# Engine and DMA-queue reassignment in the GDN small-block inverse and the diff-attention rotary step of the even mixer

A Trainium2 kernel in Tile, reviewed for correctness before it was run.

## The reference

~~~python
import math
import jax, jax.numpy as jnp
from jax import lax
import numpy as np
D_MODEL = 1024
BATCH = 1
SEQ = 512
DEPTH = 2
GDN_HEADS = 4
GDN_HEAD_DIM = 128
CONV_WIDTH = 4
GDN_CHUNK = 64
DIFF_HEADS = 4
DIFF_QK_DIM = 64
DIFF_V_DIM = 2 * DIFF_QK_DIM
FOX_HEADS = 8
FOX_HEAD_DIM = D_MODEL // FOX_HEADS
D_FF = 4 * D_MODEL
PLE_DIM = 256
ROPE_THETA = 10000.0
Q_BLOCK = 128
EPS = 1e-6
NEG_INF = -1e30
N_EVEN = (DEPTH + 1) // 2
N_ODD = DEPTH // 2
GDN_QK = GDN_HEADS * GDN_HEAD_DIM
GDN_V = GDN_HEADS * GDN_HEAD_DIM
DIFF_Q = DIFF_HEADS * 2 * DIFF_QK_DIM
DIFF_V = DIFF_HEADS * DIFF_V_DIM
EVEN_SPLITS = [3 * GDN_QK, GDN_V, GDN_HEADS, GDN_HEADS, DIFF_Q, DIFF_Q, DIFF_V]
EVEN_IN = sum(EVEN_SPLITS)
EVEN_MIX = GDN_V + DIFF_V
ODD_MIX = FOX_HEADS * FOX_HEAD_DIM
ODD_SPLITS = [ODD_MIX, ODD_MIX, ODD_MIX, ODD_MIX, FOX_HEADS]
ODD_IN = sum(ODD_SPLITS)
kernel_name = 'hybrid_gdn_diffattn_fox_trunk'
def split_cols(t, sizes):
    offs = np.concatenate([[0], np.cumsum(sizes)]).tolist()
    return [t[..., offs[i]:offs[i + 1]] for i in range(len(sizes))]
def rms_norm(x, w):
    xf = x.astype(jnp.float32)
    y = xf * lax.rsqrt(jnp.mean(xf * xf, axis=-1, keepdims=True) + EPS)
    return (y * w.astype(jnp.float32)).astype(x.dtype)
def l2_norm(x):
    return x * lax.rsqrt(jnp.sum(x * x, axis=-1, keepdims=True) + EPS)
def rope_tables(positions, dim):
    inv_freq = ROPE_THETA ** (-jnp.arange(0, dim, 2, dtype=jnp.float32) / dim)
    ang = positions.astype(jnp.float32)[..., None] * inv_freq
    return jnp.cos(ang), jnp.sin(ang)
def apply_rope(x, cos, sin):
    shape = cos.shape[:2] + (1,) * (x.ndim - 3) + cos.shape[2:]
    c, s = cos.reshape(shape), sin.reshape(shape)
    x1, x2 = jnp.split(x.astype(jnp.float32), 2, axis=-1)
    return jnp.concatenate([x1 * c - x2 * s, x2 * c + x1 * s], axis=-1)
def causal_conv(x, w):
    K = w.shape[0]
    T = x.shape[1]
    xp = jnp.pad(x, ((0, 0), (K - 1, 0), (0, 0)))
    return sum(xp[:, i:i + T] * w[i] for i in range(K))
def causal_mask(start, T):
    return (start + jnp.arange(Q_BLOCK))[:, None] >= jnp.arange(T)[None, :]
def block_starts(T):
    return jnp.arange(T // Q_BLOCK) * Q_BLOCK
def gated_delta_rule(q, k, v, g, beta):
    B, H, T, dk = q.shape
    dv = v.shape[-1]
    C = GDN_CHUNK
    N = T // C
    chunk = lambda t: t.reshape(B, H, N, C, *t.shape[3:])
    q = chunk(q * dk ** -0.5)
    k = chunk(k)
    v = chunk(v)
    beta = chunk(beta)
    gc = jnp.cumsum(chunk(g), axis=-1)
    incl = jnp.tril(jnp.ones((C, C), dtype=bool))
    strict = jnp.tril(jnp.ones((C, C), dtype=bool), -1)
    decay = jnp.where(incl, jnp.exp(jnp.where(incl, gc[..., :, None] - gc[..., None, :], 0.0)), 0.0)
    kb = k * beta[..., None]
    kk = jnp.einsum('bhncd,bhnsd->bhncs', kb, k) * decay
    a_mat = jnp.where(strict, kk, 0.0) + jnp.eye(C, dtype=kk.dtype)
    rhs = jnp.concatenate([v * beta[..., None], kb * jnp.exp(gc)[..., None]], axis=-1)
    sol = lax.linalg.triangular_solve(a_mat, rhs, left_side=True, lower=True, unit_diagonal=True)
    u, w = sol[..., :dv], sol[..., dv:]
    qk = jnp.where(incl, jnp.einsum('bhncd,bhnsd->bhncs', q, k) * decay, 0.0)
    q_dec = q * jnp.exp(gc)[..., None]
    k_dec = k * jnp.exp(gc[..., -1:] - gc)[..., None]
    g_last = jnp.exp(gc[..., -1])
    def step(S, xs):
        qd, kd, uc, wc, qkc, gl = xs
        v_new = uc - jnp.einsum('bhcd,bhde->bhce', wc, S)
        o = jnp.einsum('bhcd,bhde->bhce', qd, S) + jnp.einsum('bhcs,bhse->bhce', qkc, v_new)
        S = S * gl[..., None, None] + jnp.einsum('bhcd,bhce->bhde', kd, v_new)
        return S, o
    xs = tuple(jnp.moveaxis(t, 2, 0) for t in (q_dec, k_dec, u, w, qk, g_last))
    S0 = jnp.zeros((B, H, dk, dv), jnp.float32)
    _, o = lax.scan(step, S0, xs)
    return jnp.moveaxis(o, 0, 2).reshape(B, H, T, dv)
def diff_attention(q, k, v, lam):
    B, T, H, _, d = q.shape
    dv = v.shape[-1]
    qh = q.transpose(0, 2, 3, 1, 4).astype(jnp.float32) * d ** -0.5
    kh = k.transpose(0, 2, 3, 1, 4).astype(jnp.float32)
    vh = v.transpose(0, 2, 1, 3).astype(jnp.float32)
    def block(start):
        qb = lax.dynamic_slice_in_dim(qh, start, Q_BLOCK, axis=3)
        s = jnp.einsum('bhmqd,bhmkd->bhmqk', qb, kh)
        a = jax.nn.softmax(jnp.where(causal_mask(start, T), s, NEG_INF), axis=-1)
        a = a[:, :, 0] - lam * a[:, :, 1]
        return jnp.einsum('bhqk,bhkd->bhqd', a, vh)
    o = lax.map(block, block_starts(T))
    return o.transpose(1, 0, 3, 2, 4).reshape(B, T, H, dv)
def even_mixer(h, cos, sin, w_in, conv_w, a_log, dt_bias, gdn_norm_w,
               lam_q1, lam_k1, lam_q2, lam_k2, diff_norm_w, w_out, lambda_init):
    B, T, _ = h.shape
    qkv_a, z_a, b_a, a_a, q_b, k_b, v_b = split_cols(h @ w_in, EVEN_SPLITS)
    qkv_a = jax.nn.silu(causal_conv(qkv_a, conv_w))
    q_a, k_a, v_a = split_cols(qkv_a, [GDN_QK, GDN_QK, GDN_V])
    to_heads = lambda t: t.reshape(B, T, GDN_HEADS, GDN_HEAD_DIM).transpose(0, 2, 1, 3).astype(jnp.float32)
    q_a = l2_norm(to_heads(q_a))
    k_a = l2_norm(to_heads(k_a))
    v_a = to_heads(v_a)
    beta = jax.nn.sigmoid(b_a.astype(jnp.float32)).transpose(0, 2, 1)
    g = (-jnp.exp(a_log.astype(jnp.float32))
         * jax.nn.softplus(a_a.astype(jnp.float32) + dt_bias.astype(jnp.float32))).transpose(0, 2, 1)
    o_a = gated_delta_rule(q_a, k_a, v_a, g, beta).transpose(0, 2, 1, 3)
    z = z_a.reshape(B, T, GDN_HEADS, GDN_HEAD_DIM).astype(jnp.float32)
    o_a = rms_norm(o_a, gdn_norm_w) * jax.nn.silu(z)
    q_b = apply_rope(q_b.reshape(B, T, DIFF_HEADS, 2, DIFF_QK_DIM), cos, sin)
    k_b = apply_rope(k_b.reshape(B, T, DIFF_HEADS, 2, DIFF_QK_DIM), cos, sin)
    v_b = v_b.reshape(B, T, DIFF_HEADS, DIFF_V_DIM)
    lam = (jnp.exp(jnp.sum(lam_q1.astype(jnp.float32) * lam_k1.astype(jnp.float32)))
           - jnp.exp(jnp.sum(lam_q2.astype(jnp.float32) * lam_k2.astype(jnp.float32))) + lambda_init)
    o_b = diff_attention(q_b, k_b, v_b, lam)
    o_b = rms_norm(o_b, diff_norm_w) * (1.0 - lambda_init)
    o = jnp.concatenate([o_a.reshape(B, T, GDN_V), o_b.reshape(B, T, DIFF_V)], axis=-1)
    return o.astype(h.dtype) @ w_out
def fox_mixer(h, w_in, b_forget, w_out):
    B, T, _ = h.shape
    q, k, v, gate, f = split_cols(h @ w_in, ODD_SPLITS)
    heads = lambda t: t.reshape(B, T, FOX_HEADS, FOX_HEAD_DIM).transpose(0, 2, 1, 3).astype(jnp.float32)
    qh = heads(q) * FOX_HEAD_DIM ** -0.5
    kh = heads(k)
    vh = heads(v)
    log_f = jax.nn.log_sigmoid(f.astype(jnp.float32) + b_forget.astype(jnp.float32))
    cum = jnp.cumsum(log_f, axis=1).transpose(0, 2, 1)
    def block(start):
        qb = lax.dynamic_slice_in_dim(qh, start, Q_BLOCK, axis=2)
        cb = lax.dynamic_slice_in_dim(cum, start, Q_BLOCK, axis=2)
        s = jnp.einsum('bhqd,bhkd->bhqk', qb, kh) + cb[..., :, None] - cum[:, :, None, :]
        a = jax.nn.softmax(jnp.where(causal_mask(start, T), s, NEG_INF), axis=-1)
        return jnp.einsum('bhqk,bhkd->bhqd', a, vh)
    o = lax.map(block, block_starts(T))
    o = o.transpose(1, 0, 3, 2, 4).reshape(B, T, ODD_MIX)
    o = o * jax.nn.sigmoid(gate.astype(jnp.float32))
    return o.astype(h.dtype) @ w_out
def setup_inputs(seed: int = 0) -> dict:
    key = jax.random.key(seed)
    ks = jax.random.split(key, 32)
    nrm = lambda k, shape, scale: jax.random.normal(k, shape, jnp.float32) * scale
    gain = lambda k, shape: 1.0 + 0.02 * jax.random.normal(k, shape, jnp.float32)
    dt = jnp.exp(jax.random.uniform(ks[7], (N_EVEN, GDN_HEADS), jnp.float32,
                                    math.log(0.001), math.log(0.1)))
    res_scale = (2.0 * DEPTH) ** -0.5
    return {
        'x': nrm(ks[0], (BATCH, SEQ, D_MODEL), 1.0),
        'p': nrm(ks[1], (DEPTH, BATCH, SEQ, PLE_DIM), 1.0),
        'positions': jnp.broadcast_to(jnp.arange(SEQ, dtype=jnp.int32), (BATCH, SEQ)),
        'norm_mix': gain(ks[2], (DEPTH, D_MODEL)),
        'norm_mlp': gain(ks[3], (DEPTH, D_MODEL)),
        'norm_final': gain(ks[4], (D_MODEL,)),
        'w_in_even': nrm(ks[5], (N_EVEN, D_MODEL, EVEN_IN), D_MODEL ** -0.5),
        'conv_w': nrm(ks[6], (N_EVEN, CONV_WIDTH, 3 * GDN_QK), CONV_WIDTH ** -0.5),
        'a_log': jnp.log(jax.random.uniform(ks[8], (N_EVEN, GDN_HEADS), jnp.float32, 1.0, 16.0)),
        'dt_bias': dt + jnp.log(-jnp.expm1(-dt)),
        'gdn_norm': gain(ks[9], (N_EVEN, GDN_HEAD_DIM)),
        'lam_q1': nrm(ks[10], (N_EVEN, DIFF_QK_DIM), 0.1),
        'lam_k1': nrm(ks[11], (N_EVEN, DIFF_QK_DIM), 0.1),
        'lam_q2': nrm(ks[12], (N_EVEN, DIFF_QK_DIM), 0.1),
        'lam_k2': nrm(ks[13], (N_EVEN, DIFF_QK_DIM), 0.1),
        'diff_norm': gain(ks[14], (N_EVEN, DIFF_V_DIM)),
        'w_out_even': nrm(ks[15], (N_EVEN, EVEN_MIX, D_MODEL), EVEN_MIX ** -0.5 * res_scale),
        'w_in_odd': nrm(ks[16], (N_ODD, D_MODEL, ODD_IN), D_MODEL ** -0.5),
        'b_forget': jax.random.uniform(ks[17], (N_ODD, FOX_HEADS), jnp.float32, 1.0, 4.0),
        'w_out_odd': nrm(ks[18], (N_ODD, ODD_MIX, D_MODEL), ODD_MIX ** -0.5 * res_scale),
        'w_mlp_up': nrm(ks[19], (DEPTH, D_MODEL, D_FF), D_MODEL ** -0.5),
        'w_mlp_down': nrm(ks[20], (DEPTH, D_FF, D_MODEL), D_FF ** -0.5 * res_scale),
        'w_ple_proj': nrm(ks[21], (DEPTH, PLE_DIM, D_MODEL), PLE_DIM ** -0.5 * res_scale),
        'w_ple_gate': nrm(ks[22], (DEPTH, D_MODEL, D_MODEL), D_MODEL ** -0.5),
    }
def reference(x, p, positions, norm_mix, norm_mlp, norm_final, w_in_even, conv_w, a_log, dt_bias,
              gdn_norm, lam_q1, lam_k1, lam_q2, lam_k2, diff_norm, w_out_even, w_in_odd, b_forget,
              w_out_odd, w_mlp_up, w_mlp_down, w_ple_proj, w_ple_gate):
    cos, sin = rope_tables(positions, DIFF_QK_DIM)
    for i in range(DEPTH):
        j = i // 2
        h = rms_norm(x, norm_mix[i])
        if i % 2 == 0:
            lambda_init = 0.8 - 0.6 * math.exp(-0.3 * i)
            y = even_mixer(h, cos, sin, w_in_even[j], conv_w[j], a_log[j], dt_bias[j], gdn_norm[j],
                           lam_q1[j], lam_k1[j], lam_q2[j], lam_k2[j], diff_norm[j], w_out_even[j],
                           lambda_init)
        else:
            y = fox_mixer(h, w_in_odd[j], b_forget[j], w_out_odd[j])
        x = x + y
        h = rms_norm(x, norm_mlp[i])
        x = x + jnp.square(jax.nn.relu(h @ w_mlp_up[i])) @ w_mlp_down[i]
        x = x + (p[i] @ w_ple_proj[i]) * jax.nn.sigmoid(x @ w_ple_gate[i])
    return rms_norm(x, norm_final)
_first_inputs = setup_inputs
def setup_inputs(seed=0):
    import zlib
    import numpy as np
    out = dict(_first_inputs(seed))
    spreads = {}
    factors = {'norm_mix': 4.271,
     'norm_mlp': 3.871,
     'norm_final': 2.874,
     'gdn_norm': 8.0,
     'lam_q1': 8.0,
     'lam_q2': 2.836,
     'diff_norm': 8.0,
     'b_forget': 3.984}
    for name, (base, spread) in spreads.items():
        noise = np.random.default_rng([zlib.crc32(name.encode()), seed]).standard_normal(out[name].shape)
        drawn = base * np.exp(spread * noise) if base else spread * noise
        out[name] = __import__('jax').numpy.asarray(drawn.astype(out[name].dtype))
    for name, factor in factors.items():
        out[name] = (out[name] * factor).astype(out[name].dtype)
    return out
_drawn_inputs = setup_inputs
def setup_inputs(seed=0):
    import zlib
    import numpy as np
    out = dict(_drawn_inputs(seed))
    spreads = {}
    factors = {'norm_final': 23.262,
     'lam_q1': 64.0,
     'lam_q2': 42.344,
     'diff_norm': 22.778,
     'b_forget': 21.76,
     'norm_mlp': 4.329,
     'gdn_norm': 5.598,
     'lam_k2': 8.0,
     'w_ple_gate': 29.312,
     'p': 8.0,
     'w_in_odd': 7.225,
     'w_out_odd': 7.248,
     'w_ple_proj': 8.0}
    for name, (base, spread) in spreads.items():
        noise = np.random.default_rng([zlib.crc32(name.encode()), seed]).standard_normal(out[name].shape)
        drawn = base * np.exp(spread * noise) if base else spread * noise
        out[name] = __import__('jax').numpy.asarray(drawn.astype(out[name].dtype))
    for name, factor in factors.items():
        out[name] = (out[name] * factor).astype(out[name].dtype)
    return out
~~~

## The kernel before

This version passed the check below.

Parts that the change does not touch are left out, as marked.

~~~python
import math
from contextlib import ExitStack
import numpy as np
import concourse.bass as bass
import concourse.tile as tile
from concourse import mybir
from concourse._compat import with_exitstack
F32 = mybir.dt.float32
F32R = mybir.dt.float32r
I32 = mybir.dt.int32
AF = mybir.ActivationFunctionType
ALU = mybir.AluOpType
AX = mybir.AxisListType
PSUM = bass.MemoryType.PSUM
P = 128
T = 512
NT = T // P
D = 1024
KT = D // P
FF = 4096
HA = 4
HB = 4
HC = 8
EPS = 1e-6
BIG = 3.0e38
FMAX = float(np.finfo(np.float32).max)
ROOT_MAX = 1.8446742e19
NEG = -1e30
LAMBDA_INIT = 0.8 - 0.6 * math.exp(-0.3 * 0)
C_Q, C_K, C_V, C_Z, C_BA, C_QB, C_KB, C_VB = 0, 512, 1024, 1536, 2048, 2056, 2568, 3080
R_MIX, R_MLP, R_CONV, R_GDN, R_DIFF, R_ALL = 0, 16, 32, 80, 81, 82
BASE = 16
LEVELS = [16, 32, 64]
C_SEL, C_EYE, C_INV, N_COL = 0, HC, HC + BASE, HC + BASE + 32
TWO_PI = 2.0 * math.pi
def constants():
# ... lines 37 to 39 left out
    blocks = {"ident": row == col, "le": row <= col, "gt": row > col}
    blocks["minus_base"] = row // BASE == col // BASE
    for b in LEVELS[:-1]:
        blocks[f"mu{b}"] = (row // b % 2 == 0) & (col // b == row // b + 1)
# ... lines 44 to 49 left out
    for h in range(HC):
        cols[h:104:32, C_SEL + h] = 1
    cols[r, C_EYE + r % BASE] = -1
    parts.append(cols)
    return names, np.ascontiguousarray(np.concatenate(parts, axis=1), dtype=f)
CONST_NAMES, CONST = constants()
N_MASK = len(CONST_NAMES)
N_GEN = 3
MM = 3
LAT_A, LAT_B = 1.55, 1.7
W_G, W_B, W_T, W_V, W_Q = 10.0, 22.5, 20.0, 6.0, 3.6
Z_B, DSTEP = 3, 3.47
ORDER = "a0 a1 w0 v0 v1 b0 b1 a2 a3 w2 b2 b3"
ABREAST = 2
N_SP = 10
N_ST = 5
SRAW, SWHL, SA = 8, 3, 4
ORDER_MID, ORDER_END = (1, 5, 6, 7, 3, 4, 2), (1, 2, 5, 6, 3, 7, 4)
N_HL = 8
N_WARM = 15
# ... lines 70 to 79 left out
def trunk(ctx: ExitStack, tc: tile.TileContext, I, cst, out):
    nc = tc.nc
    V, S, G, PE = nc.vector, nc.scalar, nc.gpsimd, Tensor(tc)
    cp = ctx.enter_context(tc.tile_pool(name="cp", bufs=1))
    smp = ctx.enter_context(tc.tile_pool(name="smp", bufs=10))
    rawp = ctx.enter_context(tc.tile_pool(name="rawp", bufs=3))
    whp = ctx.enter_context(tc.tile_pool(name="whp", bufs=3))
    hlp = ctx.enter_context(tc.tile_pool(name="hlp", bufs=N_HL))
    actp = ctx.enter_context(tc.tile_pool(name="actp", bufs=2))
    pmm = ctx.enter_context(tc.tile_pool(name="pmm", bufs=MM, space=PSUM))
    pax = ctx.enter_context(tc.tile_pool(name="pax", bufs=1, space=PSUM))
    def acc():
        return pmm.tile([P, T], F32, tag="mm", name="mm")
    def aux():
        return pax.tile([P, T], F32, tag="ax", name="ax", bufs=2)
    def aux2():
        return pax.tile([P, T], F32, tag="ax2", name="ax2", bufs=6 - MM)
    def hl():
        t = hlp.tile([P, 2, T], F32R, tag="hl", name="hl")
        return t[:, 0, :], t[:, 1, :]
    def hl32():
        return hlp.tile([P, 2, T], F32, tag="hl", name="hl32")
    def spare(dtype):
        return pools["x"].tile([P, 2, T], dtype, tag="spare", name="spare", bufs=2)
    def new_act():
        halves = [actp.tile([P, 4, 2, T], F32R, tag="act", name="act") for _ in range(2)]
        return [(halves[k // 4][:, k % 4, 0, :], halves[k // 4][:, k % 4, 1, :]) for k in range(KT)], halves
    def small(w, name):
        return smp.tile([P, w], F32, tag=f"sm{w}", name=name)
    def v3(ap):
        return ap.rearrange("p (i c) -> p i c", c=P)
    def mid(ap):
        return ap.unsqueeze(1).broadcast_to([P, NT, P])
    def copy_hi(hi, src):
        S.activation(out=hi, in_=src, func=AF.Copy)
# ... lines 115 to 119 left out
    ones_r = cp.tile([P, P], F32R, name="ones")
    ones = ones_r.bitcast(F32)
    V.memset(ones, 1.0)
    nhalf = cp.tile([P, 16], F32, name="nhalf")
    V.memset(nhalf, -0.5)
    S.activation(out=small(1, "warm"), in_=nhalf[:, 0:1], func=AF.Square)
    gen = cp.tile([P, N_GEN * P], F32, name="gen")
    nc.scalar.dma_start(gen[:, 0:P], cst[:, 0:P])
    ident, m_le, m_gt = (gen[:, j * P:(j + 1) * P] for j in range(3))
    cmask = cp.tile([P, P], F32, name="cmask")
    ccol = cp.tile([P, N_COL], F32, name="ccol")
    x_tok, op_bufs, pools = [], {}, {}
    dram = ctx.enter_context(tc.tile_pool(name="dram", bufs=1, space=bass.MemoryType.DRAM))
    p_out = [dram.tile([T, D], F32, name=f"p_out{j}") for j in range(2)]
    cols = cp.tile([P, R_ALL], F32, name="cols")
    def tile_of(pool, dtype, tag, parts=1):
        return pool.tile([P, parts * 4 * (256 + HC)], dtype, tag=tag, name=tag)
# ... lines 137 to 179 left out
    def narrow_steps(ws, act, pool, tag, bufs):
# ... lines 181 to 185 left out
        yt = pool.tile([P, T], F32, tag=tag, name="narrow_t", bufs=bufs)[0:16]
# ... lines 187 to 192 left out
        y = pool.tile([P, NT, 8], F32, name="narrow")
# ... lines 194 to 209 left out
    def wide_raw(src, r0, c0, pool, tag="raw"):
        raw = (tile_of(pool, F32, tag)[:, 0:1024] if tag == "raw" else
               pool.tile([P, 1024], F32, tag=tag, name=tag, bufs=op_bufs[tag])).rearrange("p (k c) -> p k c", k=2)
        nc.sync.dma_start(raw, src[r0:r0 + 2 * P, c0:c0 + 512].rearrange("(k p) c -> p k c", p=P))
        return raw
    def wide_split(raw, pool, tag="whl"):
        w = (tile_of(pool, F32R, tag, 2)[:, 0:2048] if tag == "whl" else
             pool.tile([P, 2048], F32R, tag=tag, name=tag, bufs=op_bufs[tag])).rearrange("p (j k c) -> p j k c", j=2, k=2)
# ... lines 218 to 232 left out
    class Norm:
        def __init__(self, pool, weight, parts):
            self.pool, self.parts = pool, parts
            self.ssq = pool.tile([P, NT, parts], F32, name="ssq")
            self.wb = pool.tile([P, D], F32, name="wb")
            nc.scalar.dma_start(self.wb, weight.broadcast_to([P, D]))
        def squares(self, i, c, src):
            junk = self.pool.tile([P, 512], F32, tag="sqf", name="sqf", bufs=2)[:, 0:src.shape[1]]
# ... lines 241 to 275 left out
    def even_mixer(act, first, wba):
        w_in = I["w_in_even"][0]
        with ExitStack() as es:
            gp = es.enter_context(tc.tile_pool(name="gp", bufs=1))
            def sp(name):
                return gp.tile([P, T], F32, tag="sp", name=name, bufs=N_SP)
            def st_(name):
                return gp.tile([P, T], F32, tag="st", name=name, bufs=N_ST)
            def dtmp(name):
                return gp.tile([P, T], F32, tag="d", name=name, bufs=3)
            dp = es.enter_context(tc.tile_pool(name="dp", bufs=1, space=bass.MemoryType.DRAM))
            gmask = gp.tile([P, (N_MASK - 4) * P], F32, name="gmask")
            nc.scalar.dma_start(gmask, cst[:, 3 * P:(N_MASK - 1) * P])
            gm = {n: gmask[:, j * P:(j + 1) * P] for j, n in enumerate(CONST_NAMES[3:-1])}
            wbs = gp.tile([P, KT, 16], F32R, name="wbs")
            split(wbs[:, :, 0:8], wbs[:, :, 8:16], wba)
            par = gp.tile([P, 2, HA], F32, name="par")
            nc.scalar.dma_start(par[:, 0, :], I["a_log"][0:1, :].broadcast_to([P, HA]))
            nc.scalar.dma_start(par[:, 1, :], I["dt_bias"][0:1, :].broadcast_to([P, HA]))
            st, eye = {}, ccol[:, C_EYE:C_EYE + BASE]
            def gates():
                ba = yield from narrow_steps(wbs, act, gp, "st", N_ST)
                beta = gp.tile([P, NT, HA], F32, name="beta")
                S.activation(out=beta, in_=ba[:, :, 0:HA], func=AF.Sigmoid)
                y = ba[:, :, HA:]
                V.tensor_tensor(out=y, in0=y, in1=par[:, 1, :].unsqueeze(1).broadcast_to([P, NT, HA]),
                                op=ALU.add)
                g = gp.tile([P, NT, HA], F32, name="g")
                log1pexp(g, y, [P, NT, HA], gp)
                V.scalar_tensor_tensor(out=g, in0=y, scalar=0.0, in1=g, op0=ALU.max, op1=ALU.add)
                ea = gp.tile([P, HA], F32, name="ea")
                S.activation(out=ea, in_=par[:, 0, :], func=AF.Exp)
                V.scalar_tensor_tensor(out=g, in0=g, scalar=-1.0, in1=ea.unsqueeze(1).broadcast_to([P, NT, HA]),
                                       op0=ALU.mult, op1=ALU.mult)
                gr = gp.tile([P, 2, NT, HA], F32R, name="gr")
                split(gr[:, 0], gr[:, 1], g)
                m_gtr = gp.tile([P, P], F32R, name="m_gtr")
                V.tensor_copy(out=m_gtr, in_=m_gt)
                st.update(gr=gr.bitcast(F32), m_gtr=m_gtr)
                yield 9.0
                pc = aux()
                gf = g.rearrange("p i h -> p (i h)")
                PE.matmul(pc[:, 0:16], lhsT=m_le, rhs=gf, start=True, stop=True)
                PE.matmul(pc[:, 16:32], lhsT=ones, rhs=gf, start=True, stop=True)
                cum = gp.tile([P, 2, NT, HA], F32, name="cum")
                V.tensor_copy(out=cum.rearrange("p a i h -> p (a i h)"), in_=pc[:, 0:32])
                eg = gp.tile([P, 3, NT, HA], F32, name="eg")
                V.tensor_tensor(out=eg[:, 2], in0=cum[:, 1], in1=cum[:, 0], op=ALU.subtract)
                S.activation(out=eg[:, 0:2], in_=cum, func=AF.Exp)
                S.activation(out=eg[:, 2], in_=eg[:, 2], func=AF.Exp)
                st.update(beta=beta, g=g, egc=eg[:, 0], egl=eg[:, 1], ekd=eg[:, 2])
                for h in range(ABREAST):
                    spawn(decays(h), 0.5)
                own = cum[:, 0].rearrange("p i h -> p (i h)").unsqueeze(2).broadcast_to([P, NT * HA, BASE])
                ec = gp.tile([P, NT * HA, BASE], F32, name="ec")
                G.tensor_tensor(out=ec, in0=own, in1=eye.unsqueeze(1).broadcast_to([P, NT * HA, BASE]), op=ALU.mult)
                yield 2.0
                pe = aux()
                ecf = ec.rearrange("p n c -> p (n c)")
                PE.matmul(pe[:, 0:NT * HA * BASE], lhsT=gm["minus_base"], rhs=ecf, start=True, stop=True)
                pe = pe[:, 0:NT * HA * BASE].rearrange("p (n c) -> p n c", c=BASE)
                V.tensor_tensor(out=ec, in0=own, in1=pe, op=ALU.subtract)
                V.tensor_scalar(out=ec, in0=ec, scalar1=0.0, scalar2=None, op0=ALU.min)
                S.activation(out=ec, in_=ec, func=AF.Exp)
                st["ec"] = ec.rearrange("p (i h) c -> p i h c", h=HA)
            def conv_tile(ps, j, name):
                y = gp.tile([P, T], F32, tag="qkv", name=name, bufs=12)
                w = [cols[:, R_CONV + 12 * a + j:R_CONV + 12 * a + j + 1] for a in range(4)]
                S.activation(out=y, in_=ps, func=AF.Copy, scale=w[3])
                for a in (2, 1, 0):
                    d = 3 - a
                    V.scalar_tensor_tensor(out=y[:, d:], in0=ps[:, :T - d], scalar=w[a], in1=y[:, d:],
                                           op0=ALU.mult, op1=ALU.add)
                return y
            def silu(*tiles):
                for y in tiles:
                    S.activation(out=y, in_=y, func=AF.Silu)
            def hcol(name, h):
                return st[name][:, :, h]
            def bc(ap):
                return ap.broadcast_to([P, NT, P])
            def decays(h):
                parts = []
                for a in range(2):
                    b = st_("b").bitcast(F32R)
                    G.tensor_tensor(out=v3(b), in0=mid(m_le), in1=bc(st["gr"][:, a, :, h]), op=ALU.mult)
                    parts.append(b)
                yield 2.0
                et = sp("et")
                pdt = aux()
                for a, b in enumerate(parts):
                    PE.matmul(pdt, lhsT=st["m_gtr"], rhs=b, start=a == 0, stop=a == 1)
                S.activation(out=et, in_=pdt, func=AF.Exp)
                G.tensor_tensor(out=v3(et), in0=v3(et), in1=mid(m_le), op=ALU.mult)
                decay[h] = et
            def small_inverses(pair):
                lc, n = small_l[pair], 2 * NT
                lsc = dp.tile([P // BASE, BASE * n * BASE], F32, tag="lsc", name="lsc", bufs=1)
                nc.scalar.dma_start(lsc.rearrange("b (r n) -> b r n", r=BASE), lc.rearrange("p h i c -> p (h i c)"))
                lb = gp.tile([P, BASE, n, BASE], F32, tag="lb", name="lb", bufs=1)
                for a in range(P // BASE):
                    nc.scalar.dma_start(lb[a * BASE:(a + 1) * BASE].rearrange("p r i c -> p (r i c)"),
                                        lsc[a:a + 1, :].broadcast_to([BASE, BASE * n * BASE]))
                yield 10.0
                xc = small_w[pair].rearrange("p h i c -> p (h i) c")
                tmp = gp.tile([P, n, BASE], F32, tag="xt", name="xt", bufs=1)
                for c in range(BASE - 1, 0, -1):
                    G.tensor_tensor(out=tmp[:, :, 0:c], in0=lb[:, c, :, 0:c],
                                      in1=xc[:, :, c].broadcast_to([P, n, c]), op=ALU.mult)
                    G.tensor_tensor(out=xc[:, :, 0:c], in0=xc[:, :, 0:c], in1=tmp[:, :, 0:c], op=ALU.add)
                yield 10.0
                solved.append(pair)
            def gdn_head(h, qT, kT):
                while len(done) < h + 1 - ABREAST or h >= ABREAST and h not in vts:
                    yield 2.0
                if h >= ABREAST:
                    yield from decays(h)
                blk = [slice(i * P, (i + 1) * P) for i in range(NT)]
                pair, sub = h // 2, h % 2
                pg = aux()
                for i in range(NT):
                    PE.matmul(pg[:, blk[i]], lhsT=kT[:, blk[i]], rhs=kT[:, blk[i]], start=True, stop=True)
                pk = aux()
                for i in range(NT):
                    PE.transpose(pk[:, blk[i]], kT[:, blk[i]], ident)
                sq, kk = st_("sqk"), gp.tile([P, 2, NT], F32, tag="kk", name="kk", bufs=ABREAST)
                for i in range(NT):
                    S.activation(out=sq[:, blk[i]], in_=pk[:, blk[i]], func=AF.Square, accum_out=kk[:, 0, i:i + 1])
                kd = sp("kd")
                S.activation(out=kd, in_=pk, func=AF.Copy)
                dg = st_("dg")
                V.tensor_tensor(out=v3(dg), in0=v3(pg), in1=mid(gm["minus_base"]), op=ALU.mult)
                second = pair in small_l
                if not second:
                    small_l[pair] = gp.tile([P, 2, NT, BASE], F32, tag="lc", name="lc", bufs=1)
                    small_w[pair] = gp.tile([P, 2, NT, BASE], F32, tag="xc", name="xc", bufs=2)
                ag, xs = small_l[pair][:, sub], small_w[pair][:, sub]
                V.tensor_reduce(out=ag, in_=dg.rearrange("p (i b c) -> p i c b", i=NT, c=BASE), axis=AX.X, op=ALU.add)
                while h not in decay or "ec" not in st:
                    yield 1.0
                et = decay[h]
                u = sp("u")
                V.tensor_tensor(out=u, in0=pg, in1=et, op=ALU.mult)
                V.tensor_tensor(out=ag, in0=ag, in1=st["ec"][:, :, h, :], op=ALU.mult)
                yield 1.0
                n2 = kk[:, 0]
                V.tensor_scalar(out=n2, in0=n2, scalar1=EPS, scalar2=None, op0=ALU.add)
                s = small(NT, "s")
                V.reciprocal(out=s, in_=n2)
                V.tensor_tensor(out=s, in0=s, in1=hcol("beta", h), op=ALU.mult)
                V.tensor_tensor(out=xs, in0=eye.unsqueeze(1).broadcast_to([P, NT, BASE]),
                                in1=s.broadcast_to([P, NT, BASE]), op=ALU.mult)
                nk = small(NT, "nk")
                G.tensor_tensor(out=nk, in0=n2, in1=nhalf[:, 0:NT], op=ALU.pow)
                G.tensor_tensor(out=n2, in0=n2, in1=nk, op=ALU.mult)
                yield 1.5
                pb = aux()
                PE.matmul(pb[:, 0:NT * BASE], lhsT=gm["minus_base"], rhs=xs.rearrange("p i c -> p (i c)"), start=True,
                          stop=True)
                V.tensor_tensor(out=ag, in0=pb[:, 0:NT * BASE].rearrange("p (i c) -> p i c", c=BASE), in1=ag,
                                op=ALU.mult)
                if second:
                    spawn(small_inverses(pair), 0.5)
                pq = aux()
                for i in range(NT):
                    PE.matmul(pq[:, blk[i]], lhsT=kT[:, blk[i]], rhs=qT[:, blk[i]], start=True, stop=True)
                V.tensor_tensor(out=et, in0=pq, in1=et, op=ALU.mult)
                G.tensor_tensor(out=v3(kd), in0=v3(kd), in1=bc(hcol("ekd", h)), op=ALU.mult)
                pq = aux()
                for i in range(NT):
                    PE.transpose(pq[:, blk[i]], qT[:, blk[i]], ident)
                sq, eq = st_("sqq"), kk[:, 1]
                for i in range(NT):
                    S.activation(out=sq[:, blk[i]], in_=pq[:, blk[i]], func=AF.Square, accum_out=eq[:, i:i + 1])
                V.tensor_scalar(out=eq, in0=eq, scalar1=EPS, scalar2=EPS * P, op0=ALU.add, op1=ALU.mult)
                yield 2.0
                while h not in vts or PE.time < vts[h][1]:
                    yield 1.0
                vT = vts[h][0]
# ... lines 455 to 460 left out
                while pair not in solved:
                    yield 1.0
                x, xc = sp("x"), small_w[pair][:, sub]
                for i in range(NT):
                    G.tensor_tensor(out=x[:, blk[i]].rearrange("p (b c) -> p b c", c=BASE),
                                    in0=xc[:, i, :].unsqueeze(1).broadcast_to([P, P // BASE, BASE]),
                                    in1=gm["minus_base"].rearrange("p (b c) -> p b c", c=BASE), op=ALU.mult)
                yield 2.0
                z = sp("z")
# ... lines 470 to 477 left out
                for lv in LEVELS:
                    y, wide, full = st_("yy"), lv < 32, lv == P // 2
                    ub = u
                    if not full:
# ... lines 482 to 486 left out
                        else:
                            for j in range(64 // lv):
                                c = slice((2 * j + 1) * lv, (2 * j + 2) * lv)
                                G.tensor_tensor(out=cut(ub, lv)[:, j::64 // lv], in0=v3(u)[:, :, c],
                                                in1=mu[:, c].unsqueeze(1).broadcast_to([P, NT, lv]), op=ALU.mult)
                            V.memset(y[:, 0:T // 2], 0.0)
                    top, low = (slice(0, lv), slice(lv, P)) if full else (slice(0, P), slice(0, P))
# ... lines 494 to 529 left out
                for n in range(NT):
                    vn = gp.tile([P, P], F32, tag="vn", name="vn", bufs=2 * ABREAST)
                    if n:
                        pr = aux()
                        PE.matmul(pr[:, 0:P], lhsT=kT[:, blk[n]], rhs=state, start=True, stop=True)
                        rest = gp.tile([P, P], F32, tag="vn", name="rest", bufs=2 * ABREAST)
# ... lines 536 to 544 left out
                    if n < NT - 1:
                        ps = aux()
                        PE.matmul(ps[:, 0:P], lhsT=kd[:, blk[n]], rhs=vn, start=True, stop=True)
                        new = gp.tile([P, P], F32, tag="state", name="state", bufs=2 * ABREAST)
# ... lines 549 to 557 left out
                        PE.matmul(pr[:, 0:P], lhsT=qT[:, blk[n]], rhs=state, start=True, stop=True)
                        S.activation(out=o[:, blk[n]], in_=pr[:, 0:P], func=AF.Copy,
                                     scale=st["egc"][:, n, h:h + 1])
                        V.tensor_tensor(out=o[:, blk[n]], in0=po[:, 0:P], in1=o[:, blk[n]], op=ALU.add)
                    else:
                        V.tensor_copy(out=o[:, blk[n]], in_=po[:, 0:P])
                    if n < NT - 1:
                        state = new
                        yield 1.0
                sq = st_("sqo")
                ss = small(NT, "sso")
                for i in range(NT):
                    S.activation(out=sq[:, blk[i]], in_=o[:, blk[i]], func=AF.Square, accum_out=ss[:, i:i + 1])
                ro = small(NT, "ro")
                V.scalar_tensor_tensor(out=ss, in0=ss, scalar=1.0 / P, in1=eq, op0=ALU.mult, op1=ALU.add)
                G.tensor_tensor(out=ro, in0=ss, in1=nhalf[:, 0:NT], op=ALU.pow)
                V.tensor_tensor(out=v3(o), in0=v3(o), in1=bc(ro), op=ALU.mult)
                yield 7.0
                pt = aux()
                for i in range(NT):
                    PE.transpose(pt[:, blk[i]], o[:, blk[i]], ident)
                S.activation(out=qT, in_=pt, func=AF.Copy, scale=cols[:, R_GDN:R_GDN + 1])
                done.append(h)
            def diff_values(c):
                w = wload(w_in, [(C_VB + 256 * c, 256)])
                for i in range(NT):
                    ps = acc()
                    yield from gemm_tok_steps(ps[:, 0:256], w, act, i)
                    S.activation(out=vt[i][:, 256 * c:256 * c + 256].bitcast(F32), in_=ps[:, 0:256], func=AF.Copy)
            def project_a(h):
                c = h * P
                tiles = []
                w = wload(w_in, [(C_Q + c, P), (C_K + c, P)]) if h else first
                pair = [acc(), acc()]
                steps = [gemm_steps(pair[m], w, m, act) for m in range(2)]
                if h == 0:
                    for _ in zip(*steps):
                        yield
                for m, ps in enumerate(pair):
                    yield from steps[m]
                    tiles.append(conv_tile(ps, 4 * m + h, "qk"[m] + "T"))
                    if h < ABREAST:
                        silu(tiles[-1])
                heads_a.append(tiles[0])
                late.extend(tiles if h >= ABREAST else [])
                spawn(gdn_head(h, *tiles), W_G)
            def values_a(h):
                w = wload(w_in, [(C_V + h * P, 2 * P)])
                for m in range(2):
                    ps = acc()
                    yield from gemm_steps(ps, w, m, act)
                    late.append(conv_tile(ps, 8 + h + m, "vT"))
                silu(*late)
                for m in range(2):
                    vts[h + m] = late[m - 2], PE.time + W_V * LAT_A
                late.clear()
            def project_b(h):
                c = h * P
                w = wload(w_in, [(C_QB + c, P), (C_KB + c, P)])
                qk = []
                for m in range(2):
                    ps = acc()
                    yield from gemm_steps(ps, w, m, act)
                    rot = dtmp("rot")
                    for b in range(4):
                        S.activation(out=rot[32 * b:32 * b + 32], in_=ps[32 * (b ^ 1):32 * (b ^ 1) + 32], func=AF.Copy)
                    a = dtmp("a")
                    cosr, sinr = rope
                    V.tensor_tensor(out=a, in0=ps, in1=cosr, op=ALU.mult)
                    G.tensor_tensor(out=rot, in0=rot, in1=sinr, op=ALU.mult)
                    V.tensor_tensor(out=a, in0=a, in1=rot, op=ALU.add)
                    maps = hl()
                    own = [slice(0, 64), slice(64, P)]
                    for j, t in enumerate(maps):
                        copy_hi(t[own[j]], a[own[j]])
                    if m == 0:
                        for j, t in enumerate(maps):
                            sub_lo(t[own[1 - j]], a[own[j]], t[own[j]])
                    else:
                        low = gp.tile([P, T], F32R, tag="kl", name="kl", bufs=2)
                        for j, t in enumerate(maps):
                            sub_lo(low[own[j]], a[own[j]], t[own[j]])
                            (copy_hi if j else V.tensor_copy)(t[own[1 - j]], t[own[j]].bitcast(F32))
                        maps = *maps, low
                    qk.append(maps)
                qks[h] = qk, PE.time + W_Q * LAT_B
            def project_z(c):
                w = wload(w_in, [(C_Z + 256 * c, 256)])
                pz = []
                for m in range(2):
                    pz.append(acc())
                    yield from gemm_steps(pz[m], w, m, act)
                zt = [dtmp("zt") for _ in range(2)]
                for m in range(2):
                    S.activation(out=zt[m], in_=pz[m], func=AF.Silu)
                for m, t in enumerate(zt):
                    V.tensor_tensor(out=t, in0=t, in1=heads_a[2 * c + m], op=ALU.mult)
                    hi, lo = hl()
                    split(hi, lo, t)
                    heads_o[2 * c + m] = (hi, lo)
            def head_of_b(h):
                while h not in qks or PE.time < qks[h][1] or len(started) < h:
                    yield 1.0
                yield from diff_head(h, qks[h][0], vt, lam[0], gp, heads_o, started, done_b, spawn)
            def tables():
                lam.append(lam_col(gp, st_))
                yield from rope_tables(gp, dtmp, rope)
            def spawn(g, after, lat=LAT_A):
                chains.append([PE.time + after * lat, g, lat])
            late, small_l, small_w, solved = [], {}, {}, []
            chains, done, done_b, started, heads_a, heads_o = [], [], [], [], [], [None] * (HA + HB)
            qks, vts, decay = {}, {}, {}
            always = lambda: True
            rope, lam = [], []
            vt = [t for _ in range(2) for t in hl()]
            spawn(gates(), 3.0)
            spawn(tables(), W_T)
            for h in range(HB):
                spawn(head_of_b(h), W_B, LAT_B)
            def when_b(h):
                return lambda: len(rope) == 2 and len(done_b) >= h - 1
            jobs = {f"a{h}": (always, project_a(h)) for h in range(HA)}
            jobs.update((f"w{h}", (always, values_a(h))) for h in range(0, HA, 2))
            jobs.update((f"v{c}", (always, diff_values(c))) for c in range(2))
            jobs.update((f"b{h}", (when_b(h), project_b(h))) for h in range(HB))
            fill = [jobs[n] for n in ORDER.split()]
            fill += [(lambda: len(done) >= 2 and len(done_b) >= 2, project_z(0)), (lambda: len(done) == HA and len(done_b) >= Z_B, project_z(1))]
            fill += [(always, p_proj(j, st_)) for j in range(2)]
            while chains or fill:
                due = [c for c in chains if c[0] <= PE.time]
                free = [f for f in fill if f[0]()]
                if due:
                    c = min(due, key=lambda c: c[0])
                    wait = next(c[1], None)
                    if wait is None:
                        chains.remove(c)
                    else:
                        c[0] = PE.time + wait * c[2]
                elif free:
# ... lines 697 to 701 left out
    def log1pexp(dst, y, shape, pool):
        a = pool.tile(shape, F32, name="l1_a")
# ... lines 704 to 706 left out
        u = pool.tile(shape, F32, name="l1_u")
        V.tensor_scalar(out=u, in0=a, scalar1=1.0, scalar2=None, op0=ALU.add)
        S.activation(out=dst, in_=u, func=AF.Ln)
        d = pool.tile(shape, F32, name="l1_d")
# ... lines 711 to 715 left out
    def lam_col(gp, st_):
        work = st_("lam_w")
        lv = work[:, 0:256].rearrange("p (a c) -> p a c", a=4)
        for j, n in enumerate(("lam_q1", "lam_k1", "lam_q2", "lam_k2")):
            nc.scalar.dma_start(lv[:, j, :], I[n][0:1, :].broadcast_to([P, 64]))
        pr = work[:, 256:384].rearrange("p (a c) -> p a c", a=2)
        V.tensor_tensor(out=pr, in0=lv[:, 0::2, :], in1=lv[:, 1::2, :], op=ALU.mult)
        sm = gp.tile([P, 2], F32, name="lam_sm")
        V.tensor_reduce(out=sm, in_=pr, axis=AX.X, op=ALU.add)
        S.activation(out=sm, in_=sm, func=AF.Exp)
        lam = gp.tile([P, 1], F32, name="lam")
# ... lines 727 to 729 left out
    def rope_tables(gp, st_, res):
        nf = 32
        posi = gp.tile([P, NT], I32, name="posi")
        nc.scalar.dma_start(posi, I["positions"][0].rearrange("(i p) -> p i", p=P))
        pos = gp.tile([P, NT], F32, name="pos")
        V.tensor_copy(out=pos, in_=posi)
        work = st_("rope").rearrange("p (a i f) -> p a i f", a=4, f=nf)
        ang, k = work[:, 0], work[:, 1]
        V.tensor_tensor(out=ang, in0=pos.broadcast_to([P, NT, nf]),
                        in1=ccol[:, C_INV:C_INV + nf].unsqueeze(1).broadcast_to([P, NT, nf]), op=ALU.mult)
        magic = 1.5 * 2.0 ** 23
        parts = []
# ... lines 742 to 756 left out
        lim = 3.14159250259
        for name, shift, r in (("cosr", 0.25, work[:, 2]), ("sinr", 0.0, work[:, 3])):
            reduce(r, ang, 1.0, shift)
            if shift:
# ... lines 761 to 769 left out
        for name, w in turned:
# ... lines 771 to 773 left out
            t = gp.tile([P, T], F32, name=name)
# ... lines 775 to 781 left out
    def diff_head(h, qk, vt, lam, gp, heads, started, done, spawn):
        o = gp.tile([P, T], F32, tag="do", name="do", bufs=2)
        def probs(i):
            n = (i + 1) * P
            pr, cf = [], []
            for m in range(2):
# ... lines 788 to 793 left out
                p = gp.tile([P, T], F32, tag=f"p{m}", name=f"p{m}", bufs=3 - m)
# ... lines 795 to 805 left out
        def values(i, pr):
# ... lines 807 to 810 left out
            at = gp.tile([P, T], F32, tag="at", name="at", bufs=1)
# ... lines 812 to 830 left out
    def diff_norm(h, o, gp, heads, done):
        sq = gp.tile([P, T], F32, tag="at", name="dsq", bufs=1)
# ... lines 833 to 837 left out
        rsqrt(r, ss, NT, 256.0 / P, big=FMAX / P)
        V.tensor_tensor(out=v3(o), in0=v3(o), in1=r.broadcast_to([P, NT, P]), op=ALU.mult)
        yield 7.0
        pt = aux2()
# ... lines 842 to 849 left out
    def odd_mixer(act, last_tile):
        w_in = I["w_in_odd"][0]
        with tc.tile_pool(name="fp", bufs=1) as fp:
            bf = fp.tile([P, HC], F32, name="bf")
            nc.scalar.dma_start(bf, I["b_forget"][0:1, :].broadcast_to([P, HC]))
            lf = [fp.tile([P, NT, 4, 32], F32R, name=f"lf{j}") for j in range(2)]
            for t in lf:
                G.memset(t.bitcast(F32), 0.0)
            sums = []
            lhs = [fp.tile([104, T], F32R, name=f"lhs{j}") for j in range(2)]
            rhs = [fp.tile([104, T], F32R, name=f"rhs{j}") for j in range(2)]
            pts = [fp.tile([P, 2, 13, P], F32R, name=f"pt{j}") for j in range(1)]
# ... lines 862 to 871 left out
            y = fp.tile([P, NT, HC], F32, name="y")
            def forget_gates():
                V.tensor_tensor(out=y, in0=y, in1=bf.unsqueeze(1).broadcast_to([P, NT, HC]), op=ALU.add)
                lp = fp.tile([P, NT, HC], F32, name="flp")
                log1pexp(lp, y, [P, NT, HC], fp)
                V.scalar_tensor_tensor(out=lp, in0=y, scalar=0.0, in1=lp, op0=ALU.min, op1=ALU.subtract)
                lp = lp.unsqueeze(2).broadcast_to([P, NT, 4, HC])
                split(*(t[:, :, :, 0:HC] for t in lf), lp)
                s = fp.tile([P, T], F32, tag="gate", name="sums", bufs=3).bitcast(F32R)
# ... lines 881 to 896 left out
            def fox_head(h, q, k, vg, gate):
# ... lines 898 to 904 left out
                def probs(i):
# ... lines 906 to 911 left out
                    p = fp.tile([P, T], F32, tag="p", name="p", bufs=3)
# ... lines 913 to 941 left out
            def project_qk(h):
                w = wload(w_in, [(h * P, P), (D + h * P, P)])
                qk = []
                for m in range(2):
                    ps = acc()
                    gemm(ps, w, m, act)
                    qt = fp.tile([P, 2, T], F32R, tag="qk", name="qk", bufs=6)
# ... lines 949 to 957 left out
            def project_v(g):
                n = 256 if g else 256 + HC
                w = wload(w_in, [(2 * D + 256 * g, 256), (4 * D, HC)][:1 + (g == 0)])
                vg = [(fp.tile([P, NT, P], F32R, tag="vh", name="vh", bufs=4),
                       fp.tile([P, NT, P], F32R, tag="vl", name="vl", bufs=4)) for _ in range(2)]
# ... lines 963 to 972 left out
            def project_gate(w, m):
                ps = acc()
                gemm(ps, w, m, act)
                t = fp.tile([P, T], F32, tag="gate", name="gate", bufs=3)
# ... lines 977 to 995 left out
    def out_proj(w, heads, norm, pairs):
        act, halves = new_act()
        with tc.tile_pool(name="op", bufs=1) as op:
# ... lines 999 to 1017 left out
    TO = {1: ("X", 0, 0), 5: ("Z", 1, 1), 6: ("X", 0, 1), 7: ("X", 1, 1), 3: ("Z", 0, 1), 4: ("X", 1, 0), 2: ("Y", 0, 0)}
    def down_products(w, g, us, mp, order):
# ... lines 1020 to 1059 left out
        def left(p):
            if p in (1, 2, 4):
                return u(*{1: (0, 0), 2: (0, 1), 4: (1, 1)}[p])
            if p == 5:
                n = [mp.tile([P, 2, 256], F32, tag="sn", name="sn", bufs=2) for _ in range(2)]
# ... lines 1065 to 1072 left out
        for p in order:
            ws = [wide_split(t, mp, "swhl") for t in right(p)]
            acts = []
            for t in left(p):
                a = mp.tile([P, 2, 2, 256], F32R, tag="sa", name="sa", bufs=SA)
# ... lines 1078 to 1097 left out
    def mlp(layer, act, last_tile):
        up, down = I["w_mlp_up"][layer], I["w_mlp_down"][layer]
        with tc.tile_pool(name=f"mp{layer}", bufs=1) as mp:
            op_bufs.update(sraw=SRAW, swhl=SWHL)
            def up_steps(g, us):
                for c in range(4):
# ... lines 1104 to 1112 left out
                    for m in range(2):
# ... lines 1114 to 1118 left out
                        r = mp.tile([P, T], F32, tag="r", name="r", bufs=1)
# ... lines 1120 to 1148 left out
    def ple(layer, xs, halves, pj, last_tiles, pool, norm):
# ... lines 1150 to 1153 left out
        if final:
            ot = [pool.tile([P, D], F32, name=f"ot{i}") for i in range(NT)]
            part = pool.tile([P, NT], F32, name="part")
# ... lines 1157 to 1173 left out
        for n, (c0, width) in enumerate(spans):
# ... lines 1175 to 1178 left out
            for i in range(NT):
# ... lines 1180 to 1184 left out
                sg = pool.tile([P, 512], F32, tag="sg", name="sg", bufs=3)[:, 0:width]
# ... lines 1186 to 1213 left out
    dnorm = cp.tile([P, 1], F32, name="dnorm")
    with tc.tile_pool(name="ip", bufs=1) as ip:
        xr = [ip.tile([P, D], F32, name=f"xr{i}") for i in range(NT)]
        for i in range(NT):
            nc.sync.dma_start(xr[i], I["x"][0, i * P:(i + 1) * P, :])
        rows = ip.tile([R_ALL, P], F32, name="rows")
# ... lines 1220 to 1227 left out
        ssx = ip.tile([P, NT], F32, name="ssx")
        xn = [ip.tile([P, D], F32, name=f"xn{i}") for i in range(NT)]
# ... lines 1230 to 1250 left out
        wba = cp.tile([P, KT, 8], F32, name="wba")
# ... lines 1252 to 1271 left out
    for layer in range(2):
        if layer == 0:
            heads = even_mixer(act, first, wba)
            w, pairs = I["w_out_even"][0], (0, 2, 3, 1)
            xp = pools["x"] = ctx.enter_context(tc.tile_pool(name="xp", bufs=1))
            for i in range(NT):
                x_tok.append(xp.tile([P, D], F32, name=f"x_tok{i}"))
# ... lines 1279 to 1282 left out
        with tc.tile_pool(name=f"np{layer}", bufs=1) as pool:
# ... lines 1284 to 1286 left out
        with tc.tile_pool(name=f"qp{layer}", bufs=1) as pool:
# ... lines 1288 to 1292 left out
INPUTS = ['x', 'p', 'positions', 'norm_mix', 'norm_mlp', 'norm_final', 'w_in_even', 'conv_w', 'a_log', 'dt_bias',
          'gdn_norm', 'lam_q1', 'lam_k1', 'lam_q2', 'lam_k2', 'diff_norm', 'w_out_even', 'w_in_odd', 'b_forget',
          'w_out_odd', 'w_mlp_up', 'w_mlp_down', 'w_ple_proj', 'w_ple_gate']
def kernel(**inputs):
# ... lines 1297 to 1300 left out
    for name in INPUTS:
        a = np.ascontiguousarray(inputs[name])
        arrays[name] = a
        aps[name] = nc.dram_tensor(name, a.shape, mybir.dt.from_np(a.dtype), kind="ExternalInput").ap()
    arrays["shape_constants"] = CONST
    cst = nc.dram_tensor("shape_constants", CONST.shape, F32, kind="ExternalInput").ap()
    out = nc.dram_tensor("out", (1, T, D), F32, kind="ExternalOutput").ap()
# ... lines 1308 to 1312 left out
~~~

## The change

The change rebalances the even mixer. The DRAM bounce that replicates the 16-wide blocks in `small_inverses` leaves the ScalarE DMA queue for the GpSimd queue, so ScalarE's instruction stream no longer carries those nine issues per pair. The serial multiply-add recurrence on `xc`, and the `rot * sinr` product in `project_b`, move from GpSimd to VectorE, which is faster at two-input elementwise work. The arithmetic, the tiles and the order of the code stay the same.

~~~diff
--- before.py
+++ after.py
@@ -370,20 +370,20 @@
                 decay[h] = et
             def small_inverses(pair):
                 lc, n = small_l[pair], 2 * NT
                 lsc = dp.tile([P // BASE, BASE * n * BASE], F32, tag="lsc", name="lsc", bufs=1)
-                nc.scalar.dma_start(lsc.rearrange("b (r n) -> b r n", r=BASE), lc.rearrange("p h i c -> p (h i c)"))
+                G.dma_start(lsc.rearrange("b (r n) -> b r n", r=BASE), lc.rearrange("p h i c -> p (h i c)"))
                 lb = gp.tile([P, BASE, n, BASE], F32, tag="lb", name="lb", bufs=1)
                 for a in range(P // BASE):
-                    nc.scalar.dma_start(lb[a * BASE:(a + 1) * BASE].rearrange("p r i c -> p (r i c)"),
-                                        lsc[a:a + 1, :].broadcast_to([BASE, BASE * n * BASE]))
+                    G.dma_start(lb[a * BASE:(a + 1) * BASE].rearrange("p r i c -> p (r i c)"),
+                                lsc[a:a + 1, :].broadcast_to([BASE, BASE * n * BASE]))
                 yield 10.0
                 xc = small_w[pair].rearrange("p h i c -> p (h i) c")
                 tmp = gp.tile([P, n, BASE], F32, tag="xt", name="xt", bufs=1)
                 for c in range(BASE - 1, 0, -1):
-                    G.tensor_tensor(out=tmp[:, :, 0:c], in0=lb[:, c, :, 0:c],
+                    V.tensor_tensor(out=tmp[:, :, 0:c], in0=lb[:, c, :, 0:c],
                                       in1=xc[:, :, c].broadcast_to([P, n, c]), op=ALU.mult)
-                    G.tensor_tensor(out=xc[:, :, 0:c], in0=xc[:, :, 0:c], in1=tmp[:, :, 0:c], op=ALU.add)
+                    V.tensor_tensor(out=xc[:, :, 0:c], in0=xc[:, :, 0:c], in1=tmp[:, :, 0:c], op=ALU.add)
                 yield 10.0
                 solved.append(pair)
             def gdn_head(h, qT, kT):
                 while len(done) < h + 1 - ABREAST or h >= ABREAST and h not in vts:
@@ -623,9 +623,9 @@
                         S.activation(out=rot[32 * b:32 * b + 32], in_=ps[32 * (b ^ 1):32 * (b ^ 1) + 32], func=AF.Copy)
                     a = dtmp("a")
                     cosr, sinr = rope
                     V.tensor_tensor(out=a, in0=ps, in1=cosr, op=ALU.mult)
-                    G.tensor_tensor(out=rot, in0=rot, in1=sinr, op=ALU.mult)
+                    V.tensor_tensor(out=rot, in0=rot, in1=sinr, op=ALU.mult)
                     V.tensor_tensor(out=a, in0=a, in1=rot, op=ALU.add)
                     maps = hl()
                     own = [slice(0, 64), slice(64, P)]
                     for j, t in enumerate(maps):
~~~

## The check

The check is the build for the chip, then a run in the instruction-level simulator with its race detector on. The run must end, and the outputs must be finite and agree with the reference within bounds. The ways it can end:

A. it passes
B. a data race: two accesses to the same memory (SBUF, PSUM or DRAM) that nothing orders, a PSUM bank conflict among them
C. a semaphore race: a wait that different increments can meet, or an increment or clear that is not ordered with a wait and can change what the wait sees
D. deadlock or hang: instructions wait on each other for ever, whether the build finds the cycle, the simulator stops, or the run times out
E. NaN or inf turns up in an output or on the way
F. wrong values: finite, but they differ from the reference by more than the check allows
G. a read of memory that was never written or still holds another tile's data, or an access out of bounds
H. the build refuses the kernel: no space, an operand or instruction that the hardware rules do not allow, or a check of the builder such as low-precision accumulation
I. the chip stops the program with an error

## The review, before the run

**DRAM bounce, `lc` -> `lsc` -> `lb`.**
- VectorE writes `lc` through `ag`. One DMA stores it to `lsc`, eight DMAs broadcast rows of `lsc` into `lb`, and VectorE now reads `lb`.
- All of these are pool tiles, `lsc` included (`dp` is a DRAM pool). Tile therefore derives the store-to-load wait, the waits on all eight loads before `lb[:, c, :, 0:c]`, and the reuse waits for `bufs=1` on `lc` and `lb`.
- A shared queue would not order the store before the loads. The Trainium skill's "DMA: Bandwidth & Descriptors" says only the completion semaphore does. Tile supplies that wait, as it did on the ScalarE queue.

**Semaphore counts.**
- Each pair issues 1 + 8 = 9 DMAs, and Tile has 8 software-DMA processors. If they are taken in rotation, the ninth DMA shares one with the store.
- That ninth DMA is a load of `lsc`, so it already waits for the store to finish.
- For the second pair, the store must wait until VectorE has written `lc`. Its loads must wait until the last VectorE read of `lb`, and that read followed all eight loads. No increments from the two pairs' loads overlap.

**DMA legality.**
- There is no cast: `lc`, `lsc` and `lb` are all F32. There is no transpose, and PSUM is not touched.
- The store moves 128 rows of 512 B. Each load moves 16 rows of 2048 × 4 = 8 KiB from a repeated source, and repetition is allowed on the source side.
- The `[8,16,128]` against `[128,128]` shapes are the ones that already built.

**Software-descriptor scratch.**
- No other GpSimd DMA appears in the visible code, so the 16 KiB carveout has to exist. The `kernel()` lines that construct `nc` are not shown.
- A count from the visible tile lines gives about 105 KiB for `cp`, `smp`, `rawp`, `whp`, `hlp` and `actp`. `gp` adds about 103 KiB: `sp` 20, `st` 10, `qkv` 24, `lb` 8, `p0`/`p1` 10, and so on.
- The total is just under 208 KiB, which is 224 minus 16. The kernel looks sized to leave the carveout in place. The change adds no tile.

**Recurrence on VectorE.**
- `tmp[:, :, 0:c]` is written before it is read on every trip, c = 15 down to 1.
- The second op updates `xc[:, :, 0:c]` in place with identical input and output patterns. Column `c` is not in the range written on trip `c`.
- Consecutive ops depend on each other on one engine, and Tile adds those waits as it does for the other VectorE chains.
- All operands start at partition 0, so the two-SBUF-input quadrant hazard does not arise. `tensor_tensor` has no 2-port mode, so no split-half overlap can occur in place.
- The broadcast operand `xc[:, :, c].broadcast_to([P, n, c])` has the same form as `s.broadcast_to([P, NT, BASE])`, which VectorE already takes.

**`rot` in `project_b`.** ScalarE writes four 32-partition pieces, VectorE multiplies by `sinr` in place, then VectorE adds into `a`. The PSUM tile `ps` keeps the same readers. `rot` and `sinr` are full SBUF tiles.

**Slots and deadlock.**
- Generator progress depends on `PE.time` and on Python lists and dicts such as `done`, `solved` and `vts`. None of these depends on which engine runs an op.
- First writes per tag, and the lifetimes of `lb`, `xt`, `lc`, `lsc` and `d`, keep their code order.
- GpSimd can stall on a DMA that waits for `lc`, but `lc` comes from earlier code and needs no later GpSimd work. A VectorE port claim only delays descriptor generation.

**Numerics.** The same fp32 multiplies and adds run in the same order, so results should match the passing version. No new read precedes a write.

**Least trusted place.** `G.dma_start` deserves the least trust, because it brings the software descriptor path into a kernel whose visible DMAs are all hardware-generated. The SBUF count and the plain F32 patterns largely close this.

Chances: A 93%, B 1.5%, C 0.5%, D 1.5%, E 0.3%, F 0.7%, G 0.5%, H 1.7%, I 0.3%.

Forecast: A

## The result

The version passed the check. It also gave the right result on a Trainium2 chip.

## Which parts matter

Each of these was run through the same check:

- the change without its part at lines 374 to 378 (from `nc.scalar.dma_start(lsc.rearrange("b (r n) -> b r n", r=BASE), lc.rear`) of the kernel before: passed the check
- the change without its part at lines 383 to 385 (from `G.tensor_tensor(out=tmp[:, :, 0:c], in0=lb[:, c, :, 0:c],`) of the kernel before: passed the check
- the change without its part at lines 627 to 627 (from `G.tensor_tensor(out=rot, in0=rot, in1=sinr, op=ALU.mult)`) of the kernel before: passed the check

## Why

The version holds because the three parts move work to other engines and leave the tiles, operands, arithmetic and code order unchanged. Tile derives the waits afresh for the new placement. Three further runs each left one part out, and each passed, so no part is needed to hide a fault in another.

**The DRAM bounce.** VectorE's last write to `lc` is the multiply into `ag`. The store `G.dma_start(lsc.rearrange("b (r n) -> b r n", r=BASE), ...)` reads `lc` and writes `lsc`. Eight loads then read rows of `lsc` into `lb`.
- Sharing the GpSimd queue does not order these DMAs. Tile does, because `lsc` comes from the DRAM pool `dp` and `lb` from `gp`, so both are tracked tiles.
- On the second pair, the loads into `lb` must wait for the first pair's VectorE reads. `bufs=1` forces this reuse.
- An `lsc` buffer outside Tile's tracking, with no completion wait, could let a load fetch old bytes (not run).

**The recurrence on VectorE.** `for c in range(BASE - 1, 0, -1)` makes 15 trips of two instructions, so 30 per pair, each dependent on the one before.
- The Trainium skill's "VectorE: DVE Perf Modes" says a VectorE instruction can read its predecessor's output stale when no semaphore stands between them. The move therefore relies on Tile's same-engine read-after-write waits.
- Trip `c` reads columns `0:c` and column `c` of `xc`, and of `xc` it writes columns `0:c` only. Descending `c` means column `c` already has every contribution from higher columns.
- Widening the slices to `0:c + 1` would also add a product into column `c` and change the values (not run).
- The in-place add has the same access pattern on input and output, and `tensor_tensor` has no mode that splits one operand over two ports.

**The rotary product.** ScalarE writes `rot` in four 32-partition pieces. VectorE multiplies it by `sinr` in place and adds it to `a`. The write, the multiply and the add all name the tile `rot`, so the dependences follow it to the new engine. A VectorE instruction may take one tensor input from PSUM; the moved multiply takes none, since `ps` is read only by the ScalarE copies and the `cosr` product.

**Deadlock.** In code order, the VectorE multiply that finishes `ag` stands first, in `gdn_head`. `spawn(small_inverses(pair), 0.5)` stands after it, and the store is traced after that. Within a pair the store on GpSimd waits for the VectorE write. With `bufs=1` the next pair's first VectorE write to `lc` waits for that store, so these waits all point to earlier code. The visible GpSimd work that feeds `ag`, the product into `ec`, is earlier still, behind `while h not in decay or "ec" not in st`. On that in-order engine, a store issued ahead of GpSimd work that `lc` needs, and still waiting for `lc`, would close a cycle (not run).

**Software descriptors.** The visible code issues no other DMA from GpSimd. The build accepted the nine per pair, and the run without the first part also passed. Both descriptor paths are therefore accepted here.

**Not settled.** The runs do not show which semaphores carried the nine DMAs, how much SBUF remained, or whether the kernel became faster.

## On a chip

This version also gave the right result on a Trainium2 chip, so correctness there is shown for that run. What stays open is time: "SBUF — State Buffer" in the Trainium skill says GpSimd cannot write DMA descriptors while VectorE runs a 2-port mode, so the moved DMAs may start late, and no timing is shown.

## The review in hindsight

The forecast was right. Two steps decided it. The first was "All of these are pool tiles, `lsc` included (`dp` is a DRAM pool)", which gave every DMA and the VectorE reads a tracked dependence whichever queue issues them. The second was "`lc` comes from earlier code and needs no later GpSimd work", which closed the deadlock that a blocking DMA on the GpSimd stream could have brought.

The review also worked out the column ranges of the recurrence trip by trip instead of relying on the change being a mere renaming of engines.

The weak support was the SBUF sum. It came out "just under 208 KiB" from visible tile lines only, so it could not prove that the descriptor carveout was reserved, and the review rightly left some chance on H. The build accepted the kernel, which settles H but does not show the size of the carveout. The remark on nine DMAs over eight processors rested on "If they are taken in rotation", which no run shows; the check, with its race detector on, reported no semaphore race.

## What to carry to other kernels

When work moves between engines or DMA queues, check that every buffer on the path, DRAM scratch included, is one whose dependences are tracked, because neither a shared DMA queue nor one engine's program order can be relied on to make a write visible to the next read. Check also that nothing a blocked DMA waits for depends on later work of the engine that issues it. For an in-place recurrence, write out which columns each trip reads and writes before trusting the move.
